# Earlier loading of the expert value tables, and a finer hand-over of the last routing-table block between the router and the dense expert pass

A Trainium2 kernel in Tile, reviewed for correctness before it was run.

## The reference

~~~python
import math
import jax
import jax.numpy as jnp
from jax import lax
import numpy as np
D_MODEL = 1024
BATCH = 1
SEQ = 512
DEPTH = 2
GRID_W = 64
CTX_LEN = 256
SSM_WIDTH = D_MODEL // 4
SSM_GROUP = 16
SSM_GROUPS = SSM_WIDTH // SSM_GROUP
SSM_STATE = 64
SSM_DT_MIN = 1e-3
SSM_DT_MAX = 1e-1
SSM_RE_MAX = -1e-4
DIFF_HEADS = D_MODEL // 256
DIFF_DH = 64
DIFF_WIDTH = DIFF_HEADS * 2 * DIFF_DH
NA_HEADS = D_MODEL // 256
NA_DH = 64
NA_WIDTH = NA_HEADS * NA_DH
NA_WIN_H = 8
NA_WIN_W = 16
ATTN_BLOCK = 128
ROPE_THETA = 10000.0
ROPE_FREQS = DIFF_DH // 4
IN_SPLITS = (SSM_WIDTH, DIFF_WIDTH, DIFF_WIDTH, DIFF_WIDTH, NA_WIDTH, NA_WIDTH, NA_WIDTH, D_MODEL, D_MODEL, D_MODEL)
IN_WIDTH = sum(IN_SPLITS)
PEER_HEADS = 8
PEER_NKEYS = 128
PEER_EXPERTS = PEER_NKEYS ** 2
PEER_DHALF = 128
PEER_TOPK = 16
PEER_CHUNK = 128
RMS_EPS = 1e-6
NEG_INF = -1e30
kernel_name = 'hybrid_s5_diffattn_natten_peer'
def rmsnorm(x, g):
    xf = x.astype(jnp.float32)
    y = xf * lax.rsqrt(jnp.mean(xf * xf, axis=-1, keepdims=True) + RMS_EPS)
    return (y * g.astype(jnp.float32)).astype(x.dtype)
def rope_half(x, ang):
    f = ang.shape[-1]
    cos = jnp.cos(ang).astype(x.dtype)
    sin = jnp.sin(ang).astype(x.dtype)
    x1, x2 = x[..., :f], x[..., f:]
    return jnp.concatenate([x1 * cos - x2 * sin, x2 * cos + x1 * sin], axis=-1)
def rope_2d(x, ang_r, ang_c):
    half = x.shape[-1] // 2
    return jnp.concatenate([rope_half(x[..., :half], ang_r), rope_half(x[..., half:], ang_c)], axis=-1)
def _lin_combine(e1, e2):
    a1, b1 = e1
    a2, b2 = e2
    return a1 * a2, a2 * b1 + b2
def ssm_discretise(lam_re, lam_im, log_step, b_re, b_im):
    lam = lax.complex(jnp.minimum(lam_re.astype(jnp.float32), SSM_RE_MAX), lam_im.astype(jnp.float32))
    lam_dt = lam * jnp.exp(log_step.astype(jnp.float32))[:, None]
    lam_bar = jnp.exp(lam_dt)
    b = lax.complex(b_re.astype(jnp.float32), b_im.astype(jnp.float32))
    b_bar = ((lam_bar - 1.0) / lam)[..., None] * b
    return lam_dt, lam_bar, b_bar
def ssm_scan(u, lam_bar, b_bar, reverse):
    bu = jnp.einsum('blgp,gnp->blgn', u.astype(jnp.complex64), b_bar)
    a = jnp.broadcast_to(lam_bar, (1, u.shape[1]) + lam_bar.shape)
    _, s = lax.associative_scan(_lin_combine, (a, bu), reverse=reverse, axis=1)
    return s
def ssm_glu(y, glu_w, dtype):
    bn, length = y.shape[:2]
    z = jax.nn.gelu(y.reshape(bn, length, SSM_WIDTH)).astype(dtype) @ glu_w
    val, gate = jnp.split(z, 2, axis=-1)
    return val * jax.nn.sigmoid(gate)
def ssm_mixer(u_lat, u_ctx, lam_re, lam_im, log_step, b_re, b_im, c_re, c_im, d, glu_w, with_ctx):
    bn, length, _ = u_lat.shape
    ul = u_lat.astype(jnp.float32).reshape(bn, length, SSM_GROUPS, SSM_GROUP)
    uc = u_ctx.astype(jnp.float32).reshape(bn, u_ctx.shape[1], SSM_GROUPS, SSM_GROUP)
    dd = d.astype(jnp.float32).reshape(SSM_GROUPS, SSM_GROUP)
    y_lat = dd * ul
    y_ctx = dd * uc if with_ctx else None
    for direction, reverse in ((0, False), (1, True)):
        lam_dt, lam_bar, b_bar = ssm_discretise(lam_re[direction], lam_im[direction], log_step[direction],
                                                b_re[direction], b_im[direction])
        cm = lax.complex(c_re[direction].astype(jnp.float32), c_im[direction].astype(jnp.float32))
        s_ctx = ssm_scan(uc, lam_bar, b_bar, reverse)
        s0 = s_ctx[:, 0] if reverse else s_ctx[:, -1]
        steps = (jnp.arange(length, 0, -1) if reverse else jnp.arange(1, length + 1)).astype(jnp.float32)
        carry = jnp.exp(lam_dt[None] * steps[:, None, None])
        s_lat = ssm_scan(ul, lam_bar, b_bar, reverse) + carry[None] * s0[:, None]
        y_lat = y_lat + jnp.einsum('blgn,gpn->blgp', s_lat, cm).real
        if with_ctx:
            y_ctx = y_ctx + jnp.einsum('blgn,gpn->blgp', s_ctx, cm).real
    out_lat = ssm_glu(y_lat, glu_w, u_lat.dtype)
    out_ctx = ssm_glu(y_ctx, glu_w, u_lat.dtype) if with_ctx else None
    return out_lat, out_ctx
def diff_attend(q, k, v, lam):
    bn, nh, _, lq, dh = q.shape
    nb = lq // ATTN_BLOCK
    qb = jnp.moveaxis(q.reshape(bn, nh, 2, nb, ATTN_BLOCK, dh), 3, 0)
    scale = dh ** -0.5
    def block(qi):
        s = jnp.einsum('bhmqd,bhmkd->bhmqk', qi, k).astype(jnp.float32) * scale
        p = jax.nn.softmax(s, axis=-1)
        a = (p[:, :, 0] - lam * p[:, :, 1]).astype(v.dtype)
        return jnp.einsum('bhqk,bhkd->bhqd', a, v)
    o = lax.map(block, qb)
    return jnp.moveaxis(o, 0, 2).reshape(bn, nh, lq, v.shape[-1])
def diff_mixer(q_lat, k_lat, v_lat, q_ctx, k_ctx, v_ctx, lam_qk, subln_g, lam_init, ang_r, ang_c, with_ctx):
    def qk_heads(t):
        return t.reshape(t.shape[0], t.shape[1], DIFF_HEADS, 2, DIFF_DH).transpose(0, 2, 3, 1, 4)
    def v_heads(t):
        return t.reshape(t.shape[0], t.shape[1], DIFF_HEADS, 2 * DIFF_DH).transpose(0, 2, 1, 3)
    def finish(o):
        o = rmsnorm(o, subln_g) * (1.0 - lam_init)
        return o.transpose(0, 2, 1, 3).reshape(o.shape[0], o.shape[2], DIFF_WIDTH)
    lq = lam_qk.astype(jnp.float32)
    lam = jnp.exp(jnp.sum(lq[0] * lq[1])) - jnp.exp(jnp.sum(lq[2] * lq[3])) + lam_init
    ql = rope_2d(qk_heads(q_lat), ang_r, ang_c)
    kl = rope_2d(qk_heads(k_lat), ang_r, ang_c)
    kc = qk_heads(k_ctx)
    vc = v_heads(v_ctx)
    k_all = jnp.concatenate([kc, kl], axis=3)
    v_all = jnp.concatenate([vc, v_heads(v_lat)], axis=2)
    out_lat = finish(diff_attend(ql, k_all, v_all, lam))
    out_ctx = finish(diff_attend(qk_heads(q_ctx), kc, vc, lam)) if with_ctx else None
    return out_lat, out_ctx
def dense_attend(q, k, v):
    s = jnp.einsum('bhqd,bhkd->bhqk', q, k).astype(jnp.float32) * q.shape[-1] ** -0.5
    p = jax.nn.softmax(s, axis=-1).astype(v.dtype)
    return jnp.einsum('bhqk,bhkd->bhqd', p, v)
def na_mixer(q_lat, k_lat, v_lat, q_ctx, k_ctx, v_ctx, rpb, with_ctx):
    bn, length, _ = q_lat.shape
    rows = length // GRID_W
    kh = min(NA_WIN_H, rows)
    def grid_heads(t):
        return t.reshape(bn, rows, GRID_W, NA_HEADS, NA_DH).transpose(0, 3, 1, 2, 4)
    def seq_heads(t):
        return t.reshape(bn, t.shape[1], NA_HEADS, NA_DH).transpose(0, 2, 1, 3)
    qg, kg, vg = grid_heads(q_lat), grid_heads(k_lat), grid_heads(v_lat)
    kc, vc = seq_heads(k_ctx), seq_heads(v_ctx)
    row_idx = np.clip(np.arange(rows) - kh // 2, 0, rows - kh)[:, None] + np.arange(kh)[None, :]
    kw = kg[:, :, row_idx].reshape(bn, NA_HEADS, rows, kh * GRID_W, NA_DH)
    vw = vg[:, :, row_idx].reshape(bn, NA_HEADS, rows, kh * GRID_W, NA_DH)
    cols = np.arange(GRID_W)
    col_start = np.clip(cols - NA_WIN_W // 2, 0, GRID_W - NA_WIN_W)
    col_ok = (cols[None, :] >= col_start[:, None]) & (cols[None, :] < col_start[:, None] + NA_WIN_W)
    mask = np.broadcast_to(col_ok[:, None, :], (GRID_W, kh, GRID_W)).reshape(GRID_W, kh * GRID_W)
    dr_idx = row_idx - np.arange(rows)[:, None] + NA_WIN_H - 1
    dc_idx = np.clip(cols[None, :] - cols[:, None] + NA_WIN_W - 1, 0, 2 * NA_WIN_W - 2)
    bias = rpb[:, dr_idx[:, None, :, None], dc_idx[None, :, None, :]].reshape(NA_HEADS, rows, GRID_W, kh * GRID_W)
    scale = NA_DH ** -0.5
    s_loc = jnp.einsum('bhrqd,bhrkd->bhrqk', qg, kw).astype(jnp.float32) * scale + bias.astype(jnp.float32)
    s_loc = jnp.where(mask, s_loc, NEG_INF)
    s_ctx = jnp.einsum('bhrqd,bhkd->bhrqk', qg, kc).astype(jnp.float32) * scale
    p = jax.nn.softmax(jnp.concatenate([s_loc, s_ctx], axis=-1), axis=-1).astype(vg.dtype)
    nloc = kh * GRID_W
    o = (jnp.einsum('bhrqk,bhrkd->bhrqd', p[..., :nloc], vw)
         + jnp.einsum('bhrqk,bhkd->bhrqd', p[..., nloc:], vc))
    out_lat = o.transpose(0, 2, 3, 1, 4).reshape(bn, length, NA_WIDTH)
    out_ctx = None
    if with_ctx:
        oc = dense_attend(seq_heads(q_ctx), kc, vc)
        out_ctx = oc.transpose(0, 2, 1, 3).reshape(bn, q_ctx.shape[1], NA_WIDTH)
    return out_lat, out_ctx
def merge_branches(y_ssm, y_diff, y_na, g_ssm, g_diff, g_na, w_br_ssm, w_br_diff, w_br_na, w_out):
    m = (jax.nn.sigmoid(g_ssm) * (y_ssm @ w_br_ssm)
         + jax.nn.sigmoid(g_diff) * (y_diff @ w_br_diff)
         + jax.nn.sigmoid(g_na) * (y_na @ w_br_na))
    return m @ w_out
def peer_ffn(h, wq, subkeys, u_tab, v_tab):
    bn, length, dm = h.shape
    nc = length // PEER_CHUNK
    hc = h.reshape(bn, nc, PEER_CHUNK, dm).transpose(1, 0, 2, 3)
    def chunk(hb):
        q = (hb @ wq).reshape(bn, PEER_CHUNK, PEER_HEADS, 2, PEER_DHALF)
        s = jnp.einsum('bchxd,hxnd->bchxn', q, subkeys).astype(jnp.float32)
        sv, si = lax.top_k(s, PEER_TOPK)
        cand = (sv[..., 0, :, None] + sv[..., 1, None, :]).reshape(bn, PEER_CHUNK, PEER_HEADS, PEER_TOPK * PEER_TOPK)
        cidx = (si[..., 0, :, None] * PEER_NKEYS + si[..., 1, None, :]).reshape(bn, PEER_CHUNK, PEER_HEADS, PEER_TOPK * PEER_TOPK)
        best, pos = lax.top_k(cand, PEER_TOPK)
        eidx = jnp.take_along_axis(cidx, pos, axis=-1)
        g = jax.nn.softmax(best, axis=-1).astype(hb.dtype)
        act = jax.nn.gelu(jnp.einsum('bchkd,bcd->bchk', u_tab[eidx], hb))
        return jnp.einsum('bchk,bchkd->bcd', g * act, v_tab[eidx])
    out = lax.map(chunk, hc)
    return out.transpose(1, 0, 2, 3).reshape(bn, length, dm)
def setup_inputs(seed: int = 0) -> dict:
    key = jax.random.key(seed)
    ks = jax.random.split(key, 32)
    f32 = jnp.float32
    def nrm(k, shape, scale):
        return jax.random.normal(k, shape, f32) * scale
    G, N, P = SSM_GROUPS, SSM_STATE, SSM_GROUP
    n_idx = jnp.arange(N, dtype=f32)
    return {
        'x': nrm(ks[0], (BATCH, SEQ, D_MODEL), 1.0),
        'c': nrm(ks[1], (BATCH, D_MODEL), 1.0),
        'ctx': nrm(ks[2], (BATCH, CTX_LEN, D_MODEL), 1.0),
        'c_ctx': nrm(ks[3], (D_MODEL,), 1.0),
        'ada_w': nrm(ks[4], (DEPTH, D_MODEL, 6 * D_MODEL), 0.5 * D_MODEL ** -0.5),
        'ada_b': nrm(ks[5], (DEPTH, 6 * D_MODEL), 0.01),
        'norm1_g': 1.0 + nrm(ks[6], (DEPTH, D_MODEL), 0.01),
        'norm2_g': 1.0 + nrm(ks[7], (DEPTH, D_MODEL), 0.01),
        'w_in': nrm(ks[8], (DEPTH, D_MODEL, IN_WIDTH), D_MODEL ** -0.5),
        'ssm_lambda_re': -0.5 + nrm(ks[9], (DEPTH, 2, G, N), 0.01),
        'ssm_lambda_im': math.pi * n_idx + nrm(ks[10], (DEPTH, 2, G, N), 0.01),
        'ssm_log_step': jax.random.uniform(ks[11], (DEPTH, 2, G), f32, math.log(SSM_DT_MIN), math.log(SSM_DT_MAX)),
        'ssm_b_re': nrm(ks[12], (DEPTH, 2, G, N, P), (2 * P) ** -0.5),
        'ssm_b_im': nrm(ks[13], (DEPTH, 2, G, N, P), (2 * P) ** -0.5),
        'ssm_c_re': nrm(ks[14], (DEPTH, 2, G, P, N), (2 * N) ** -0.5),
        'ssm_c_im': nrm(ks[15], (DEPTH, 2, G, P, N), (2 * N) ** -0.5),
        'ssm_d': nrm(ks[16], (DEPTH, SSM_WIDTH), 1.0),
        'ssm_glu_w': nrm(ks[17], (DEPTH, SSM_WIDTH, 2 * SSM_WIDTH), SSM_WIDTH ** -0.5),
        'diff_lambda': nrm(ks[18], (DEPTH, 4, DIFF_DH), 0.1),
        'diff_subln_g': 1.0 + nrm(ks[19], (DEPTH, 2 * DIFF_DH), 0.01),
        'na_rpb': nrm(ks[20], (DEPTH, NA_HEADS, 2 * NA_WIN_H - 1, 2 * NA_WIN_W - 1), 0.02),
        'w_br_ssm': nrm(ks[21], (DEPTH, SSM_WIDTH, D_MODEL), SSM_WIDTH ** -0.5),
        'w_br_diff': nrm(ks[22], (DEPTH, DIFF_WIDTH, D_MODEL), DIFF_WIDTH ** -0.5),
        'w_br_na': nrm(ks[23], (DEPTH, NA_WIDTH, D_MODEL), NA_WIDTH ** -0.5),
        'w_out': nrm(ks[24], (DEPTH, D_MODEL, D_MODEL), D_MODEL ** -0.5),
        'peer_wq': nrm(ks[25], (DEPTH, D_MODEL, PEER_HEADS * 2 * PEER_DHALF), D_MODEL ** -0.5),
        'peer_subkeys': nrm(ks[26], (DEPTH, PEER_HEADS, 2, PEER_NKEYS, PEER_DHALF), PEER_DHALF ** -0.5),
        'peer_u': nrm(ks[27], (DEPTH, PEER_EXPERTS, D_MODEL), D_MODEL ** -0.5),
        'peer_v': nrm(ks[28], (DEPTH, PEER_EXPERTS, D_MODEL), 0.5),
        'final_norm_g': 1.0 + nrm(ks[29], (D_MODEL,), 0.01),
    }
def reference(x, c, ctx, c_ctx, ada_w, ada_b, norm1_g, norm2_g, w_in, ssm_lambda_re, ssm_lambda_im,
              ssm_log_step, ssm_b_re, ssm_b_im, ssm_c_re, ssm_c_im, ssm_d, ssm_glu_w, diff_lambda,
              diff_subln_g, na_rpb, w_br_ssm, w_br_diff, w_br_na, w_out, peer_wq, peer_subkeys, peer_u,
              peer_v, final_norm_g):
    length = x.shape[1]
    t = jnp.arange(length)
    freqs = ROPE_THETA ** (-jnp.arange(ROPE_FREQS, dtype=jnp.float32) / ROPE_FREQS)
    ang_r = (t // GRID_W).astype(jnp.float32)[:, None] * freqs
    ang_c = (t % GRID_W).astype(jnp.float32)[:, None] * freqs
    split_idx = [int(i) for i in np.cumsum(IN_SPLITS)[:-1]]
    x_lat, x_ctx = x, ctx
    for l in range(DEPTH):
        with_ctx = l < DEPTH - 1
        lam_init = 0.8 - 0.6 * math.exp(-0.3 * l)
        m_lat = (jax.nn.silu(c) @ ada_w[l] + ada_b[l])[:, None, :]
        m_ctx = jax.nn.silu(c_ctx) @ ada_w[l] + ada_b[l]
        sh1, sc1, g1, sh2, sc2, g2 = jnp.split(m_lat, 6, axis=-1)
        csh1, csc1, cg1, csh2, csc2, cg2 = jnp.split(m_ctx, 6, axis=-1)
        h_lat = rmsnorm(x_lat, norm1_g[l]) * (1.0 + sc1) + sh1
        h_ctx = rmsnorm(x_ctx, norm1_g[l]) * (1.0 + csc1) + csh1
        pl = jnp.split(h_lat @ w_in[l], split_idx, axis=-1)
        pc = jnp.split(h_ctx @ w_in[l], split_idx, axis=-1)
        ys_l, ys_c = ssm_mixer(pl[0], pc[0], ssm_lambda_re[l], ssm_lambda_im[l], ssm_log_step[l],
                               ssm_b_re[l], ssm_b_im[l], ssm_c_re[l], ssm_c_im[l], ssm_d[l], ssm_glu_w[l], with_ctx)
        yd_l, yd_c = diff_mixer(pl[1], pl[2], pl[3], pc[1], pc[2], pc[3], diff_lambda[l], diff_subln_g[l],
                                lam_init, ang_r, ang_c, with_ctx)
        yn_l, yn_c = na_mixer(pl[4], pl[5], pl[6], pc[4], pc[5], pc[6], na_rpb[l], with_ctx)
        mix_l = merge_branches(ys_l, yd_l, yn_l, pl[7], pl[8], pl[9],
                               w_br_ssm[l], w_br_diff[l], w_br_na[l], w_out[l])
        x_lat = x_lat + g1 * mix_l
        h2 = rmsnorm(x_lat, norm2_g[l]) * (1.0 + sc2) + sh2
        x_lat = x_lat + g2 * peer_ffn(h2, peer_wq[l], peer_subkeys[l], peer_u[l], peer_v[l])
        if with_ctx:
            mix_c = merge_branches(ys_c, yd_c, yn_c, pc[7], pc[8], pc[9],
                                   w_br_ssm[l], w_br_diff[l], w_br_na[l], w_out[l])
            x_ctx = x_ctx + cg1 * mix_c
            h2c = rmsnorm(x_ctx, norm2_g[l]) * (1.0 + csc2) + csh2
            x_ctx = x_ctx + cg2 * peer_ffn(h2c, peer_wq[l], peer_subkeys[l], peer_u[l], peer_v[l])
    return rmsnorm(x_lat, final_norm_g)
_drawn_inputs = setup_inputs
def setup_inputs(seed=0):
    import zlib
    import numpy as np
    out = dict(_drawn_inputs(seed))
    spreads = {}
    factors = {'ada_b': 2.911,
     'norm1_g': 8.0,
     'norm2_g': 4.249,
     'ssm_lambda_re': 200.0,
     'ssm_lambda_im': 30.032,
     'ssm_log_step': 92.312,
     'ssm_b_re': 36.2,
     'ssm_b_im': 39.528,
     'ssm_c_re': 108.408,
     'ssm_c_im': 102.52,
     'diff_subln_g': 8.0,
     'na_rpb': 8.0,
     'final_norm_g': 200.0}
    for name, (base, spread) in spreads.items():
        noise = np.random.default_rng([zlib.crc32(name.encode()), seed]).standard_normal(out[name].shape)
        drawn = base * np.exp(spread * noise) if base else spread * noise
        out[name] = jnp.asarray(drawn.astype(out[name].dtype))
    for name, factor in factors.items():
        out[name] = (out[name] * factor).astype(out[name].dtype)
    return out
~~~

## The kernel before

This version passed the check below.

Parts that the change does not touch are left out, as marked.

~~~python
import math
from contextlib import ExitStack, contextmanager
from itertools import zip_longest
import numpy as np
import concourse.bass as bass
from concourse import mybir
F32 = mybir.dt.float32
F32R = mybir.dt.float32r
F16 = mybir.dt.float16
I32 = mybir.dt.int32
U32 = mybir.dt.uint32
AF = mybir.ActivationFunctionType
ALU = mybir.AluOpType
AX = mybir.AxisListType
PSUM = bass.MemoryType.PSUM
DRAM = bass.MemoryType.DRAM
DEPTH, D, NT = 2, 1024, 768
LCTX, LLAT = 256, 512
SG, SN, SP = 16, 64, 16
CH, NC = 8, 96
EPS = 1e-6
MAGIC = 12582912.0
GSCALE = 16384.0
STAIRS = [(0, 1, 16, 0), (1, 2, 8, 16), (2, 3, 5, 24), (3, 4, 4, 29), (4, 5, 3, 33), (5, 8, 2, 36), (8, 16, 1, 42)]
PAIRS = 50
LAST = 4
AHEAD = 4
ROWS = 5
GROW = 5
LAG = 4
PY = 2.0
GATHER = (0.9, 0.6)
class Pieces:
    def __init__(self, tiles):
        self.tiles = tiles
    def __getitem__(self, at):
        p, k, *c = at
        return self.tiles[k // 4][(p, k % 4, *c)]
class Net:
# ... lines 40 to 55 left out
    def setup(self, es):
        tc, nc = self.tc, self.nc
        self.const = es.enter_context(tc.tile_pool(name="const", bufs=1))
        self.dram = es.enter_context(tc.tile_pool(name="dram", bufs=1, space=DRAM))
        c = self.const
        self.ident = c.tile([128, 128], F32, name="ident")
        self.dma(self.ident, self.a["eye"])
        self.iota = c.tile([128, 128], F32, name="iota")
        self.dma(self.iota, self.a["iota"])
        self.starts = c.tile([128, 16], F32, name="starts")
        self.dma(self.starts, self.a["starts"])
        self.sel = c.tile([5, 2], F32, name="sel")
        self.dma(self.sel, self.a["sel"])
        self.iota2 = c.tile([128, 128, 2], F16, name="iota2")
        nc.vector.tensor_copy(self.iota2, self.iota.unsqueeze(2).to_broadcast([128, 128, 2]))
        self.ones = c.tile([128, 128], F32, name="ones")
        nc.vector.memset(self.ones, 1.0)
        self.acol = [c.tile([128, 48, 2], F32, name=f"acol{l}") for l in range(DEPTH)]
        self.nscale = [[c.tile([128, 8, 2], F32, name=f"nscale{l}{j}") for j in range(2)] for l in range(DEPTH)]
        d = self.dram
        self.xs = d.tile([6, 128, D], F32, name="xs")
        self.arow = [d.tile([2, 6 * D], F32, name=f"arow{l}") for l in range(DEPTH)]
        self.ybuf = [d.tile([8, 128, NT], F32, name=f"ybuf{l}") for l in range(DEPTH)]
        self.qd = [[d.tile([128, 2, NT], F32, name=f"qd{l}{u}") for u in range(3)] for l in range(DEPTH)]
        self.kd = [[d.tile([128, 2, NT], F32, name=f"kd{l}{u}") for u in range(3)] for l in range(DEPTH)]
        self.vd = [[d.tile([128, 2, 6, 128], F32, name=f"vd{l}{u}") for u in range(3)] for l in range(DEPTH)]
        self.lam = [c.tile([128, 1], F32, name=f"lam{l}") for l in range(DEPTH)]
        self.subg = [c.tile([128, 1], F32, name=f"subg{l}") for l in range(DEPTH)]
        self.gbuf = [d.tile([8, 128, 3, NT], F32, name=f"gbuf{l}") for l in range(DEPTH)]
        self.gd = [d.tile([16, 128, 128, 32], F32, name=f"gd{l}") for l in range(DEPTH)]
        self.actd = [d.tile([128, 128, 512], F32, name=f"actd{l}") for l in range(DEPTH)]
        self.hn = [d.tile([128, 8, 128], F32, name=f"hn{i}") for i in range(6)]
        self.sbt = [d.tile([128, SG, 2, 128], F32, name=f"sbt{l}") for l in range(DEPTH)]
        self.scb = [d.tile([128, SG, 2, 128], F32, name=f"scb{l}") for l in range(DEPTH)]
        self.smz = [d.tile([16, SG, 240], F32, name=f"smz{l}") for l in range(DEPTH)]
        self.srot = [d.tile([128, SG, 3, NC], F32, name=f"srot{l}") for l in range(DEPTH)]
    def ps1(self, tag):
        if isinstance(self.banks[tag], str):
            tag = self.banks[tag]
        return self.banks[tag].tile([128, 512], F32, name=tag)
    def pool(self, name, bufs=1, side="left"):
        return self.tc.tile_pool(name=name, bufs=bufs, side=side, reuse_waits="tile")
    def ps2(self):
        return self.banks["stay"].tile([128, D], F32, name="stay")
# ... lines 100 to 116 left out
    @staticmethod
    def at(price, g):
        for c in g:
            yield price * c
    @contextmanager
    def psum(self, **banks):
        with ExitStack() as es:
            self.banks = {k: n if isinstance(n, str) else es.enter_context(
                self.tc.tile_pool(name=k, bufs=n, space=PSUM, reuse_waits="tile")) for k, n in banks.items()}
# ... lines 126 to 131 left out
    def row(self):
        return self.sp.tile([128, D], F32, name="raw", bufs=self.nraw)
    def chunk(self, ap, kind=""):
        n = ap.shape[-1]
        raw = self.row()
        hi = self.sp.tile([128, n], F32R, name="hi" + kind, bufs=self.npart[kind])
        self.dma(raw, ap)
        lo = self.sp.tile([128, n], F32R, name="lo" + kind, bufs=self.npart[kind])
        self.split(raw, hi, lo)
        return hi, lo
    def wchunk(self, ap):
        parts = [self.chunk(ap[:, k:k + 4].rearrange("p k n -> p (k n)")) for k in (0, 4)]
        return [Pieces([t[i].rearrange("p (k n) -> p k n", k=4) for t in parts]) for i in range(2)]
    def silu_c(self):
        nc, c = self.nc, self.const
        cc = c.tile([128, 8, 2], F32, name="cc")
        self.dma(cc, self.a["cc"])
        sc = c.tile([128, 8, 2], F32, name="sc")
        nc.scalar.activation(sc, cc, AF.Silu)
        self.csf = c.tile([128, 8, 4], F32, name="csf")
        nc.vector.memset(self.csf, 0.0)
        nc.vector.tensor_copy(self.csf[:, :, 0:2], sc)
        self.cst = c.tile([128, 8, 4], F32R, name="cst")
        nc.scalar.copy(self.cst[:, :, 0:2], sc)
        nc.vector.tensor_sub(self.cst[:, :, 2:4], sc, self.cst[:, :, 0:2].bitcast(F32))
    def ada_chunk(self, l, j, p, whole):
        nc = self.nc
        ps = self.ps1("mm")
        if whole:
            for k in (0, 4):
                w = p.tile([128, 4, 256], F32, name="adaw", bufs=4)
# ... lines 163 to 169 left out
        rows = p.tile([5, 256], F32, name="rows")
        self.dma(rows[4:5], self.a["ada_b"][l, None, 256 * j:256 * j + 256])
        nc.scalar.copy(rows[:4], ps[:4, :256])
        def spread():
# ... lines 174 to 177 left out
            if j // 4 in (2, 5):
                pr = self.ps1("mm")
                nc.tensor.matmul(pr[:2, :256], self.sel, rows, start=True, stop=True)
                r2 = p.tile([2, 256], F32, name="r2")
# ... lines 182 to 188 left out
    def norm_scale(self, l, which):
        nc, p = self.nc, self.const
        g = p.tile([128, 8], F32, name=f"ng{l}{which}")
        self.dma(g, self.a["norm_g"][l, which])
        s = self.nscale[l][which]
        at = 8 if which == 0 else 32
        nc.vector.scalar_tensor_tensor(
            s, self.acol[l][:, at:at + 8], 1.0, g.unsqueeze(2).to_broadcast([128, 8, 2]), op0=ALU.add, op1=ALU.mult)
    def cmul(self, o, x, y, t, neg=False):
        v = self.nc.vector
# ... lines 199 to 207 left out
    def exps(self, x, p, name, shape):
        v = self.nc.vector
        def t(n, dt=F32):
            return p.tile(shape, dt, name=f"{name}_{n}")
# ... lines 212 to 229 left out
    def half_angle(self, b, p, shape):
        v = self.nc.vector
        def t(n):
            return p.tile(shape, F32, name=f"ha_{n}")
# ... lines 234 to 256 left out
    def ssm_prep(self, l, p):
        nc, v = self.nc, self.nc.vector
        n = [0]
        def t(shape=(128, SG), name=None, bufs=1):
            n[0] += 1
            return p.tile(list(shape), F32, name=name or f"s{n[0]}", bufs=bufs)
# ... lines 263 to 346 left out
        H = 4
# ... lines 348 to 422 left out
    def root(self, x, scratch, p):
        ss = p.tile([128, 1], F32, name="nss", bufs=4)
# ... lines 425 to 427 left out
    def rsqrt(self, x, p, shape, name, bufs=None):
        v = self.nc.vector
        r = p.tile(shape, I32, name=name, bufs=bufs)
        t = p.tile(shape, F32, name=name + "t", bufs=bufs)
# ... lines 432 to 457 left out
    def ssm(self, l, p):
        nc, v = self.nc, self.nc.vector
        w = self.wchunk(self.a["w_in"][l, 0])
        ut = p.tile([128, 2, NT], F32, name="ut", tag="ut", bufs=1)
# ... lines 462 to 465 left out
        u = p.tile([NC, SG, CH, SP], F32, name="u", tag="u", bufs=1)
        for t in range(0, CH, 2):
            ps = self.ps1("sm")
            for y in range(2):
                for h in range(2):
                    at = 256 * y + 128 * h
                    nc.tensor.transpose(ps[:NC, at:at + 128], ut[:, h, t + y::CH], self.ident)
            yield 1.0
            nc.scalar.copy(u[:, :, t:t + 2].rearrange("c g t q -> c t g q"), ps[:NC].rearrange("c (t g q) -> c t g q", t=2, g=SG))
        yg = p.tile([NC, CH, 2 * 128], F32, name="yg", bufs=1)
        G = 2
        for g0 in range(0, SG, G):
            gs = slice(g0, g0 + G)
            bt = p.tile([128, G, 2, 128], F32, name="sbt_l")
            self.dma(bt, self.sbt[l][:, gs])
            cb = p.tile([128, G, 2, 128], F32, name="scb_l")
            self.dma(cb, self.scb[l][:, gs])
            rot = p.tile([128, G, 3, NC], F32, name="rot_l")
            self.dma(rot, self.srot[l][:, gs])
            ki = p.tile([128, G, 128], F32, name="ki")
            for t in range(CH):
                self.dma(ki[16 * t:16 * t + 16], self.smz[l][:, gs, 16 * (7 - t):16 * (7 - t) + 128])
            uc = p.tile([128, G, NC], F32, name="uc")
# ... lines 489 to 492 left out
            x = p.tile([128, 2, G, NC], F32, name="sx")
# ... lines 494 to 502 left out
            z = p.tile([128, 2, G, NC], F32, name="sz")
            tm = p.tile([128, G, NC], F32, name="st")
            self.cmul([z[:, 0], z[:, 1]], [x[:, 0], x[:, 1]], [rot[:, :, 1], rot[:, :, 2]], tm)
            rr = p.tile([128, 2, G * NC], F32, name="sr")
            rho = p.tile([128, G * NC], F32, name="srho", tag="st1")
# ... lines 508 to 511 left out
            s = p.tile([128, 2, G, NC], F32, name="ss")
# ... lines 513 to 516 left out
            for i in range(2):
                t1 = p.tile([128, G, NC], F32, name="st1")
                t2 = p.tile([128, G, NC], F32, name="st2")
# ... lines 520 to 532 left out
            y = self.gelu2(ps[:NC, :128 * G], p.tile([NC, G * 128], F32, name="ygs", tag="sz"))
# ... lines 534 to 536 left out
        gh = p.tile([128, 2, NT], F32R, name="ygh", tag="ut", bufs=1)
        gl = p.tile([128, 2, NT], F32R, name="ygl", tag="u", bufs=1)
        for h in range(2):
            for t in range(0, CH, 4):
# ... lines 541 to 547 left out
                yield 2.0
        wh, wl = [w.rearrange("p (k n) -> p k n", k=2) for w in self.chunk(self.a["glu_w"][l].rearrange("p k n -> p (k n)"))]
        for t0, n in self.ranges(l):
            for o in range(2):
                def half(j):
                    q = self.ps1("sm")
                    c = slice(128 * j, 128 * j + 128)
                    self.mm3(q[:, :n], lambda k: (wh[:, k, c], wl[:, k, c]),
                             lambda k: (gh[:, k, t0:t0 + n], gl[:, k, t0:t0 + n]), 2)
                    return q[:, :n]
                y = p.tile([128, 512], F32, name="ssy", tag="sbt_l")
# ... lines 559 to 563 left out
    def att_consts(self, l, p):
        nc, v = self.nc, self.nc.vector
        init = 0.8 - 0.6 * math.exp(-0.3 * l)
        dl = p.tile([128, 4, 64], F32, name="dl", tag="ropet", bufs=1)
        self.dma(dl, self.a["diff_lambda"][l])
        v.tensor_mul(dl[:, 0::2], dl[:, 0::2], dl[:, 1::2])
        ds = p.tile([128, 2], F32, name="ds", bufs=1)
# ... lines 571 to 575 left out
        self.rope_tab = p.tile([128, 4, 2, 64], F32, name="rope", bufs=1)
        self.dma(self.rope_tab, self.a["rope"])
    def rope(self, o, ps, j, p):
# ... lines 579 to 581 left out
        t = p.tile([128, 256], F32, name="ropet", bufs=1)
# ... lines 583 to 590 left out
    def project(self, l, unit, p):
        nc = self.nc
        first = 2 if l == DEPTH - 1 else 0
        if unit < 2:
            for dst, at, i0 in ((self.qd, 1, first), (self.kd, 3, 0)):
                w = self.wchunk(self.a["w_in"][l, at + unit])
                def turned(i, tok):
                    pt = self.ps1("mm")
                    for h in range(2):
                        nc.tensor.transpose(pt[:, 128 * h:128 * h + 128], tok[:, 128 * h:128 * h + 128], self.ident)
                    out = p.tile([128, 512], F32, name="qkv", bufs=2)
# ... lines 602 to 604 left out
                for i in range(i0, 6):
# ... lines 606 to 608 left out
                    tok = p.tile([128, 256], F32, name="tok", tag="o", bufs=2)
# ... lines 610 to 617 left out
        else:
            for dst, at, scale in ((self.qd, 7, 0.125), (self.kd, 8, 1.0)):
                w = self.wchunk(self.a["w_in"][l, at])
                for t0, n in self.ranges(l if at == 7 else 0):
                    for h in range(2):
                        out = p.tile([128, 512], F32, name="qkv", bufs=2)
# ... lines 624 to 627 left out
        for i in range(6):
            out = p.tile([128, 512], F32, name="qkv", bufs=2)
# ... lines 630 to 632 left out
    def heads(self, l, u, q0, nq, nk, p):
        nc, v = self.nc, self.nc.vector
        maps = []
        for m in range(2):
            r = slice(64 * m, 64 * m + 64)
            kr = p.tile([128, nk], F32, name="kr")
            qr = p.tile([128, nq], F32, name="qr")
# ... lines 640 to 642 left out
            kh = p.tile([128, nk], F32R, name="kh", bufs=2)
            kl = p.tile([128, nk], F32R, name="kl", bufs=2)
            nc.scalar.copy(kh, kr)
            v.tensor_sub(kl, kr, kh.bitcast(F32))
            q = p.tile([128, nq], F32R, name="q", bufs=2)
# ... lines 648 to 650 left out
        vr = p.tile([128, nk // 128, 128], F32, name="vr")
        self.dma(vr, self.vd[l][u // 2][:, u % 2, :nk // 128])
        vh, vl = [p.tile([128, nk // 128, 128], F32R, name=n) for n in ("vh", "vl")]
        self.split(vr, vh, vl)
        return maps, vh, vl
    def scores(self, parts, at, n):
        q, kh, kl = parts
        t = slice(at, at + 128)
        mm = self.nc.tensor.matmul
        r = []
# ... lines 661 to 667 left out
    def softmax(self, parts, scale, p, name):
        nc, v = self.nc, self.nc.vector
        mx = p.tile([128, 2], F32, name="mx", bufs=2)
        for i, (sc, _, _) in enumerate(parts):
            v.reduce_max(mx[:, i:i + 1], sc, axis=AX.X)
        nb = p.tile([128, 1], F32, name="nb", bufs=2)
        if len(parts) == 2:
            v.tensor_scalar(nb, mx[:, 0:1], mx[:, 1:2], -scale, op0=ALU.max, op1=ALU.mult)
        else:
            v.tensor_single_scalar(nb, mx[:, 0:1], -scale, op=ALU.mult)
        e = p.tile([128, parts[-1][2]], F32, name=name, bufs=2)
        z = p.tile([128, 2], F32, name=name + "z", bufs=2)
        for i, (sc, c0, c1) in enumerate(parts):
            nc.scalar.activation(e[:, c0:c1], sc, AF.Exp, bias=nb, scale=scale, accum_out=z[:, i:i + 1])
        if len(parts) == 2:
            v.tensor_add(z[:, 0:1], z[:, 0:1], z[:, 1:2])
        v.reciprocal(z[:, 0:1], z[:, 0:1])
# ... lines 685 to 692 left out
    def diff(self, l, u, q0, nq, nk, p):
# ... lines 694 to 697 left out
        def rest(g, a):
# ... lines 699 to 701 left out
            sq = p.tile([128, 256], F32, name="osq")
            nc.scalar.activation(sq, ps[:, :256], AF.Square)
            o = p.tile([128, 256], F32, name="o", bufs=2)
# ... lines 705 to 709 left out
            ms = p.tile([128, 2], F32, name="oms")
            v.tensor_scalar(ms, pm[:, :2], 1.0 / 128, EPS, op0=ALU.mult, op1=ALU.add)
            rs = self.rsqrt(ms, p, [128, 2], "ors")
            dg = p.tile([128, 256], F32, name="odg", tag="osq")
# ... lines 714 to 745 left out
    def turning(self, e, n, a, y, p):
        if not a:
            a.extend(p.tile([128, n // 128, 256], F32R, name=x) for x in ("ah", "al"))
        self.turn(e, n, *a, slice(y, y + 128))
        yield
    def na(self, l, u, q0, nq, nk, p):
# ... lines 752 to 755 left out
        def rest(g, r, a):
# ... lines 757 to 759 left out
            o = p.tile([128, 256], F32, name="o", bufs=2)
# ... lines 761 to 763 left out
        for m in range(2):
            h = 2 * (u - 4) + m
            if q0 >= LCTX:
                bias = p.tile([128, 14 * 64], F32, name="bias")
# ... lines 768 to 792 left out
    def gates(self, l, p):
        nc = self.nc
        for b in range(3):
            for j in range(4):
                w = self.wchunk(self.a["w_in"][l, 10 + 4 * b + j])
                for t0, n in self.ranges(l):
                    for h in range(2):
                        g = p.tile([128, 512], F32, name="gate", bufs=2)
                        nc.scalar.activation(g[:, :n], self.proj_t(w, h, t0, n, "gt"), AF.Tanh, scale=0.5)
                        self.dma(self.gbuf[l][2 * j + h, :, b, t0:t0 + n], g[:, :n])
                        yield 5.2 * n / 512
    def merge(self, l, x, t0, n, p, own, rows, ph=None):
        nc, v = self.nc, self.nc.vector
        ts = slice(t0, t0 + n)
        mh, ml = [p.tile([128, 8, n], F32R, name=a, bufs=1) for a in ("mh", "ml")]
        yh, yl = [(ph or p).tile([128, 8, n], F32R, name=a, tag="h2" + a[1], bufs=1) for a in ("yh", "yl")]
        for k in range(8):
            t = p.tile([128, n], F32, name="yt")
# ... lines 811 to 813 left out
        for j in range(4):
            w = self.wchunk(self.a["w_br"][l, j])
            for h in range(2):
                c = slice(128 * h, 128 * h + 128)
                g = p.tile([128, 3, n], F32, name="g3")
# ... lines 819 to 830 left out
        for r in sorted({1 if i < 2 else 0 for i in tiles}):
            gate[r] = p.tile([128, D], F32, name=f"g1{r}", bufs=1)
            self.dma(gate[r], self.arow[l][r:r + 1, 2 * D:3 * D].to_broadcast([128, D]))
        xt = {}
        for i in tiles:
            xt[i] = p.tile([128, D], F32, name=f"x{i - tiles[0]}", bufs=1)
            self.dma(xt[i], x[i])
        ss = p.tile([128, len(tiles), 4], F32, name="ss", bufs=1)
        h2 = None
        for j in range(4):
            w = self.wchunk(self.a["w_out"][l, j])
            c = slice(256 * j, 256 * j + 256)
            for i in reversed(tiles):
# ... lines 844 to 847 left out
                d = p.tile([128, 256], F32, name="d")
                v.scalar_tensor_tensor(d, ps[:, :256], 0.5, gate[1 if i < 2 else 0][:, c], op0=ALU.mult, op1=ALU.mult)
                v.tensor_add(xt[i][:, c], xt[i][:, c], d)
                sq = p.tile([128, 256], F32, name="sq")
# ... lines 852 to 858 left out
    def onward(self, l, pair, ss, h2, c0, rows, p):
        nc, v = self.nc, self.nc.vector
        r = 1 if pair[0][0] < 2 else 0
        ms = p.tile([128, 2], F32, name="nss")
# ... lines 863 to 865 left out
        tmp = p.tile([128, 8, 256], F32, name="ntmp", bufs=1)
        for y, (i, x) in enumerate(pair):
            yt = p.tile([128, D], F32, name="ny")
# ... lines 869 to 881 left out
    def start(self, l, p):
        nc, v = self.nc, self.nc.vector
        xt = p.tile([128, 8, NT], F32, name="xt", bufs=1)
        def units():
            x = p.tile([128, 6, D], F32, name="x6", bufs=1)
            ss = p.tile([128, 6], F32, name="ss6", bufs=1)
            for i in range(6):
                self.dma(x[:, i], self.a["x"][i])
                y = p.tile([128, D], F32, name="ny")
# ... lines 891 to 894 left out
            for i in range(6):
                xn = p.tile([128, D], F32, name="ny")
# ... lines 897 to 903 left out
        yield from self.weave((self.modulation(l, range(8), p, True), 24.0), (units(), 24.0))
        def parts():
            for g in range(3):
                t = slice(256 * g, 256 * g + 256)
# ... lines 908 to 910 left out
                yield 8.0
        yield from self.weave((parts(), 16.0), (self.modulation(l, range(8, 24), p, True), 48.0))
    def modulation(self, l, js, p, whole=False):
        spread = None
# ... lines 915 to 921 left out
    def top16(self, s, n, vals, idx, p, name):
        v = self.nc.vector
        s2 = p.tile([128, n], F32, name=name)
# ... lines 925 to 929 left out
    def chosen(self, l, c0, n, h2, got, p):
        nc = self.nc
        for y in range(n // 128):
            got.append((p.tile([128, 8, 2, 16], F32, name=f"sv{y}", bufs=1), p.tile([128, 8, 2, 16], U32, name=f"si{y}", bufs=1)))
        for h in range(8):
            w = self.wchunk(self.a["peer_wq"][l, h])
            sk = p.tile([128, 2, 128], F32, name="sk")
            self.dma(sk, self.a["subkeys"][l, :, 2 * h:2 * h + 2])
            qt = p.tile([128, 2, n], F32, name="pqt")
# ... lines 939 to 945 left out
            for y in range(n // 128):
# ... lines 947 to 950 left out
                s = p.tile([128, 256], F32, name="ps_s")
# ... lines 952 to 955 left out
    def route(self, l, sv, si, p, picks=None, at=None):
        nc, v = self.nc, self.nc.vector
        cand = p.tile([128, 8, PAIRS], F32, name="cand", bufs=1)
# ... lines 959 to 962 left out
        best = p.tile([128, 8, 16], F32, name="best", bufs=1)
        pos = p.tile([128, 8, 16], U32, name="pos", bufs=1)
# ... lines 965 to 969 left out
        cols = p.tile([128, 3, 128], F32, name="cols", bufs=1)
        pf = p.tile([128, 128], F32, name="pf", bufs=1)
        v.tensor_copy(pf, pos.rearrange("p h k -> p (h k)"))
        sf = p.tile([128, 8, 2, 16], F32, name="sf", bufs=1)
        v.tensor_copy(sf, si)
        key = p.tile([128, 8, 16], F32, name="key", bufs=1)
        thr = self.starts[:, None, :].to_broadcast([128, 8, 16])
        v.scalar_tensor_tensor(key, thr, 256.0, sf[:, :, 0], op0=ALU.mult, op1=ALU.add)
        step = p.tile([128, 8, 16], F32, name="step", bufs=1)
        v.tensor_copy(step[:, :, 0:1], key[:, :, 0:1])
        v.tensor_sub(step[:, :, 1:], key[:, :, 1:], key[:, :, :15])
        yield 1.00
        val = p.tile([128, 128], F32, name="val", tag="pos", bufs=1)
        def lookup(out, x, against, table, op):
            for h in range(0, 8, 2):
                sh = [128, 2, 16, 16]
                eq = p.tile(sh, F32, name="eq")
                v.tensor_tensor(eq, x[:, 16 * h:16 * h + 32].rearrange("p (h k) -> p h k", h=2).unsqueeze(3).to_broadcast(sh),
                                against[:, None, None, :].to_broadcast(sh), op=op)
                v.tensor_tensor(eq, eq, table[:, h:h + 2][:, :, None, :].to_broadcast(sh), op=ALU.mult)
                v.tensor_reduce(out[:, 16 * h:16 * h + 32].rearrange("p (h k) -> p h k", h=2), eq, axis=AX.X, op=ALU.add)
                yield 1.30
        yield from lookup(val, pf, self.starts, step, ALU.is_ge)
        vi = p.tile([128, 128], I32, name="vi", tag="step", bufs=1)
        v.tensor_copy(vi, val)
        v.tensor_single_scalar(vi, vi, 8, op=ALU.arith_shift_right)
        first = p.tile([128, 128], F32, name="first", tag="key", bufs=1)
        v.tensor_copy(first, vi)
        v.scalar_tensor_tensor(cols[:, 0], first, -256.0, val, op0=ALU.mult, op1=ALU.add)
        v.tensor_sub(pf, pf, first)
        yield 1.00
        yield from lookup(cols[:, 1], pf, self.iota[:, :16], sf[:, :, 1], ALU.is_equal)
        gs = cols[:, 2].rearrange("p (h k) -> p h k", h=8)
        v.tensor_tensor(gs, best, best[:, :, 0:1].to_broadcast([128, 8, 16]), op=ALU.subtract)
        nc.scalar.activation(gs, gs, AF.Exp)
        z = p.tile([128, 8], F32, name="gz")
        v.reduce_sum(z, gs, axis=AX.X)
        v.reciprocal(z, z)
        v.tensor_mul(gs, gs, z.unsqueeze(2).to_broadcast([128, 8, 16]))
        if picks is not None:
            rows, weight = picks
            nc.scalar.copy(weight, cols[:, 2])
            v.scalar_tensor_tensor(val, cols[:, 0], 128.0, cols[:, 1], op0=ALU.mult, op1=ALU.add)
            v.tensor_single_scalar(rows, val, float(128 * 128 * l), op=ALU.add)
            yield 2.00
            return
        ps = self.ps1("mm")
        for x in range(3):
            nc.tensor.transpose(ps[:, 128 * x:128 * x + 128], cols[:, x], self.ident)
        ij = p.tile([128, 2, 128], F16, name="ij", bufs=1)
        nc.scalar.copy(ij, ps[:, :256].rearrange("p (a b) -> p a b", a=2))
        gh = p.tile([128, 128], F16, name="gh", bufs=1)
        nc.scalar.activation(gh, ps[:, 256:384], AF.Copy, scale=GSCALE)
        gl = p.tile([128, 128], F16, name="gl", bufs=1)
        v.scalar_tensor_tensor(gl, ps[:, 256:384], GSCALE, gh, op0=ALU.mult, op1=ALU.subtract)
        yield 2.00
        sh = [128, 4, 128, 2]
        iota = self.iota2[:, None].to_broadcast(sh)
        def over(x, t):
            return x[:, t:t + 8].rearrange("p (a b) -> p a b", b=2).unsqueeze(2).to_broadcast(sh)
        def table(b, t0, st, oj, og, ol):
            for q in range(0, 8, 4):
                ps = self.ps1("mm")
                for z in range(4):
                    o = ps[:, 128 * z:128 * z + 128]
                    a, y = divmod(q + z, 2)
                    nc.tensor.matmul(o, oj[:, a, :, y], og[:, a, :, y], start=True, stop=False)
                    nc.tensor.matmul(o, oj[:, a, :, y], ol[:, a, :, y], start=False, stop=True)
                nc.scalar.activation(st[:, :, t0 + q:t0 + q + 4].rearrange("p i t -> p t i"),
                                     ps.rearrange("p (t i) -> p t i", t=4), AF.Copy, scale=1.0 / GSCALE)
            if t0 == 24:
                nc.scalar.dma_start(self.gd[l][at + b], st)
        last = None
        for b in range(4):
            st = p.tile([128, 128, 32], F32, name="gst", tag="gst")
            for t0 in range(0, 32, 8):
                t = 32 * b + t0
                oi, oj, og = [p.tile(sh, F16, name=n, bufs=3) for n in ("oi", "oj", "og")]
                v.tensor_tensor(oj, iota, over(ij[:, 1], t), op=ALU.is_equal)
                v.tensor_tensor(oi, iota, over(ij[:, 0], t), op=ALU.is_equal)
                v.tensor_tensor(og, oi, over(gh, t), op=ALU.mult)
                v.tensor_tensor(oi, oi, over(gl, t), op=ALU.mult)
                if last is not None:
                    table(*last)
                last = b, t0, st, oj, og, oi
                yield 2.40
        table(*last)
    def gathered(self, l, halves, rows, picks, p):
        nc, v = self.nc, self.nc.vector
        steps = [(y, table, j) for y in halves for table in ("u_rows", "v_rows") for j in range(128)]
        ahead = []
        def fetch(y, table, j):
            t = p.tile([128, D], F32, name="grow", bufs=GROW)
            d = nc.gpsimd.indirect_dma_start(out=t, out_offset=None, in_=self.a[table],
                                             in_offset=bass.IndirectOffsetOnAxis(ap=picks[y][0][:, j:j + 1], axis=0))
            if self.pace is not None:
                self.tc.add_manual_dep(d.ins, self.pace.ins.name, mybir.DependencyInfo(
                    mybir.DependencyClass.Sync, mybir.DependencyReason.DATA), reason="no faster than the tables")
            ahead.append(t)
        for k, (y, table, j) in enumerate(steps):
            for step in steps[LAG if k else 0:][k:k + 1 if k else LAG + 1]:
                fetch(*step)
            h, t = rows[y], ahead.pop(0)
            if table == "u_rows":
                if j == 0:
                    u = p.tile([128, 128], F32, name="gu")
                v.scalar_tensor_tensor(t, t, 1.0, h, op0=ALU.mult, op1=ALU.mult, accum_out=u[:, j:j + 1])
                if j == 127:
                    w = p.tile([128, 128], F32, name="gw")
                    nc.scalar.activation(w, u, AF.Gelu_apprx_tanh)
                    v.tensor_mul(w, w, picks[y][1])
            elif j == 0:
                v.tensor_scalar_mul(h, t, w[:, :1])
            else:
                v.scalar_tensor_tensor(h, t, w[:, j:j + 1], h, op0=ALU.mult, op1=ALU.add)
            yield 1.0
    def hidden_units(self, l, i, h2, n):
        uh, ul = [t.rearrange("p (k j) -> p k j", k=8) for t in
                  self.chunk(self.a["peer_u"][l, i].rearrange("p k j -> p (k j)"))]
        ps = self.ps1("s")
        c = slice(512 - n, 512)
        self.mm3(ps[:, :n], lambda k: (uh[:, k], ul[:, k]), lambda k: (h2[0][:, k, c], h2[1][:, k, c]), 8)
        return ps[:, :n]
    def early(self, l, h2, n, p):
        for i in range(128):
            act = p.tile([128, 512], F32, name="eact", bufs=3)
            self.nc.scalar.activation(act[:, :n], self.hidden_units(l, i, h2, n), AF.Gelu_apprx_tanh)
            self.nc.scalar.dma_start(self.actd[l][i, :, :n], act[:, :n])
            yield 1.0
    def experts(self, l, n, p, ends, fill, cost):
        nc, v = self.nc, self.nc.vector
        nh = n // 128
        stay = [self.ps2() for _ in range(nh)]
        parts = {}
        spent = 0.0
        def block(i):
            if i % 8 == 0:
                self.gt = p.tile([128, 4 * nh, 8, 32], F32, name="gt")
                self.dma(self.gt, self.gd[l][16 - 4 * nh:, :, i:i + 8].rearrange("b j i t -> j b i t"))
            act = p.tile([128, n], F32, name="act", bufs=3)
            self.dma(act, self.actd[l][i, :, :n])
            w = p.tile([128, n], F32, name="w")
            v.tensor_mul(w.rearrange("p (b t) -> p b t", t=32), act.rearrange("p (b t) -> p b t", t=32), self.gt[:, :, i % 8])
            wh, wl = [p.tile([128, n], F32R, name=a, bufs=LAST + 2) for a in ("wh", "wl")]
            self.split(w, wh, wl)
            parts[i] = (wh, wl, *self.chunk(self.a["peer_v"][l, i], "v"))
        def sums(i, x):
            ps, t = stay[x], slice(128 * x, 128 * x + 128)
            cs = [slice(512 * s, 512 * s + 512) for s in range(2)]
            wh, wl, vh, vl = parts[i]
            for c in cs:
                nc.tensor.matmul(ps[:, c], wh[:, t], vh[:, c], start=i == 0, stop=False)
                nc.tensor.matmul(ps[:, c], wh[:, t], vl[:, c], start=False, stop=False)
            for c in cs:
                m = nc.tensor.matmul(ps[:, c], wl[:, t], vh[:, c], start=False, stop=i == 127)
            return m
        marks = [None] * AHEAD
        for i in range(128 - LAST):
            block(i)
            for x in range(nh):
                m = sums(i, x)
            marks.append(m)
            self.pace = marks.pop(0)
            while fill is not None and spent < cost * (i + 1) / (128 - LAST):
                c = next(fill, None)
                if c is None:
                    fill = None
                else:
                    spent += c
        for _ in fill or ():
            pass
        for i in range(128 - LAST, 128):
            block(i)
        for x in range(nh):
            for i in range(128 - LAST, 128):
                sums(i, x)
            ends(x, stay[x])
    def finish(self, l, i, acc, to):
        v, p = self.nc.vector, self.sp
        r = 0 if i > 1 else 1
        if r not in self.gate:
            self.gate[r] = self.row()
            self.dma(self.gate[r], self.arow[l][r:r + 1, 5 * D:6 * D].to_broadcast([128, D]))
        x = self.row()
        self.dma(x, self.xs[i])
        v.tensor_mul(to, acc, self.gate[r])
        v.tensor_add(to, to, x)
        if l < DEPTH - 1:
            self.dma(self.xs[i], to)
        else:
            if "f" not in self.gate:
                self.gate["f"] = self.row()
                self.dma(self.gate["f"], self.a["final_g"].to_broadcast([128, D]))
            v.tensor_scalar_mul(x, to, self.root(to, x, p))
            v.tensor_mul(x, x, self.gate["f"])
            self.dma(self.out[i - 2], x)
    def renew(self, l, i, x):
        h = self.row().rearrange("p (k t) -> p k t", k=8)
        self.normed_tile(x, self.row(), h, 0 if i > 1 else 1, self.nscale[l + 1][0], self.acol[l + 1][:, 0:8], self.sp)
        self.dma(self.hn[i], h)
    def hidden(self, ph):
        self.hh = ph.tile([128, 8, NT], F32R, name="hh")
        self.hl = ph.tile([128, 8, NT], F32R, name="hl")
    def front(self, l):
        kinds = range(l, 2)
        with ExitStack() as right, ExitStack() as left:
            self.hidden(right.enter_context(self.pool("h", side="right")))
            own = right.enter_context(ExitStack())
            if l == 0:
                prep = self.ssm_prep(l, own.enter_context(self.pool("sprep", side="right")))
                with self.psum(mm=3, un=3, sm=2), self.pool("norm", 2) as p:
                    self.drain(self.weave((self.start(l, p), 40.0), (prep, 40.0), lead=True))
            else:
                prep = iter(())
                with self.pool("norm", 2, "right") as p:
                    for i in range(6):
                        t = p.tile([128, 8, 128], F32, name="hn")
# ... lines 1187 to 1205 left out
            pg = left.enter_context(self.pool("gate"))
            with self.stream(3, 4), self.psum(sc=2, mm=3, sm=2, gt=1), self.pool("att") as p:
                self.att_consts(l, p)
                self.drain(self.weave((mixers(p), 500.0 if l == 0 else 450.0), (states(), 300.0 if l == 0 else 200.0),
# ... lines 1210 to 1224 left out
    def layer(self, l):
# ... lines 1226 to 1228 left out
        with self.pool("ga", 1, "right") as pa, ExitStack() as stay:
            rows = {i: pa.tile([128, D], F32, name=f"row{i}") for i in own}
            picks = {i: (pa.tile([128, 128], U32, name=f"pick{i}"), pa.tile([128, 128], F32, name=f"pw{i}")) for i in own}
# ... lines 1232 to 1237 left out
            def routing():
                got = []
                if l == 0:
                    with self.pool("route", 2) as p:
                        yield from self.at(0.4, self.chosen(l, 0, 256, hc, got, p))
                        context.close()
                        for i in own:
                            yield from self.route(l, *got[i], p, picks=picks[i])
                    got = []
                with self.pool("route", 2) as p:
                    def rest():
                        if l == 0:
                            yield from self.chosen(l, 0, 512, h2, got, p)
                        for i in range(2, 6):
                            if i not in own:
                                yield from self.route(l, *got[i - 2], p, at=4 * (i - 2))
                    if l > 0:
                        yield from self.chosen(l, 0, 512, h2, got, p)
# ... lines 1256 to 1258 left out
            with self.pool("h2", 1, "right") as ph, ExitStack() as context:
                hc, h2 = [], []
                def parts(to, pool, n):
                    to.extend(pool.tile([128, 8, n], F32R, name=a) for a in ("h2h", "h2l"))
                    return to
                pc = context.enter_context(self.pool("hc", 1, "right"))
                self.merged(l, rows, lambda: parts(hc, pc, 256), lambda: parts(h2, ph, 512), ph)
                if l > 0:
                    context.close()
# ... lines 1268 to 1276 left out
            with self.psum(stay=n // 128), self.stream(ROWS, 2, LAST + 3), self.pool("ep", 2) as pe:
# ... lines 1278 to 1282 left out
                def ends(x, acc):
                    i = 6 - n // 128 + x
                    to = pe.tile([128, D], F32, name=f"sum{x}", bufs=1)
                    self.finish(l, i, acc, to)
                    if l < DEPTH - 1:
                        late.append((i, to))
                        while late and (x == n // 128 - 1 or x and len(late) > 1):
                            self.renew(l, *late.pop(0))
                self.experts(l, n, pe, ends, beside(), left[0] + 5.0 * len(own))
    def run(self):
# ... lines 1293 to 1315 left out
def layouts(x, c, ctx, c_ctx, ada_w, ada_b, norm1_g, norm2_g, w_in, ssm_lambda_re, ssm_lambda_im,
            ssm_log_step, ssm_b_re, ssm_b_im, ssm_c_re, ssm_c_im, ssm_d, ssm_glu_w, diff_lambda,
            diff_subln_g, na_rpb, w_br_ssm, w_br_diff, w_br_na, w_out, peer_wq, peer_subkeys, peer_u,
            peer_v, final_norm_g):
    cont = np.ascontiguousarray
    def chunks(w):
# ... lines 1322 to 1351 left out
    r["peer_u"] = cont(peer_u.reshape(DEPTH, 128, 128, 8, 128).transpose(0, 1, 4, 3, 2))
    r["peer_v"] = cont(peer_v.reshape(DEPTH, 128, 128, D))
    r["u_rows"] = cont(peer_u.reshape(DEPTH * 128 * 128, D))
    r["v_rows"] = cont(peer_v.reshape(DEPTH * 128 * 128, D))
    r["final_g"] = cont(final_norm_g[None])
    r["eye"] = np.eye(128, dtype=np.float32)
    r["iota"] = cont(np.broadcast_to(np.arange(128, dtype=np.float32), (128, 128)))
    starts = [at + nb * k for a0, a1, nb, at in STAIRS for k in range(a1 - a0)]
    r["starts"] = cont(np.broadcast_to(np.array(starts, np.float32), (128, 16)))
    r["sel"] = np.array([[1, 0], [0, 1], [1, 0], [0, 1], [1, 1]], np.float32)
    return r
def kernel(**inputs):
# ... lines 1364 to 1368 left out
    a = {k[3:]: nc.dram_tensor(k, v.shape, mybir.dt.from_np(v.dtype), kind="ExternalInput").ap() for k, v in arrays.items()}
    out = nc.dram_tensor("out", (4, 128, D), F32, kind="ExternalOutput").ap()
# ... lines 1371 to 1377 left out
~~~

## The change

The dense expert pass should start sooner after routing ends. The value table of each block is now loaded and split three blocks ahead, the first three before any work that depends on the routing. The last routing block is written to DRAM in two pieces, so that the eight expert rows needed first land early. The first read of the table is cut before the last routing block, so that only a small read waits for that last write.

~~~diff
--- before.py
+++ after.py
@@ -1037,9 +1037,11 @@
                     nc.tensor.matmul(o, oj[:, a, :, y], ol[:, a, :, y], start=False, stop=True)
                 nc.scalar.activation(st[:, :, t0 + q:t0 + q + 4].rearrange("p i t -> p t i"),
                                      ps.rearrange("p (t i) -> p t i", t=4), AF.Copy, scale=1.0 / GSCALE)
             if t0 == 24:
-                nc.scalar.dma_start(self.gd[l][at + b], st)
+                cuts = (0, 8, 128) if at + b == 15 else (0, 128)
+                for i, j in zip(cuts, cuts[1:]):
+                    nc.scalar.dma_start(self.gd[l][at + b, :, i:j], st[:, i:j])
         last = None
         for b in range(4):
             st = p.tile([128, 128, 32], F32, name="gst", tag="gst")
             for t0 in range(0, 32, 8):
@@ -1101,19 +1103,28 @@
         nh = n // 128
         stay = [self.ps2() for _ in range(nh)]
         parts = {}
         spent = 0.0
+        def table(i):
+            if i < 128:
+                tables[i] = self.chunk(self.a["peer_v"][l, i], "v")
+        tables = {}
+        for i in range(3):
+            table(i)
         def block(i):
+            table(i + 3)
             if i % 8 == 0:
                 self.gt = p.tile([128, 4 * nh, 8, 32], F32, name="gt")
-                self.dma(self.gt, self.gd[l][16 - 4 * nh:, :, i:i + 8].rearrange("b j i t -> j b i t"))
+                cuts = (0, 4 * nh - 1, 4 * nh) if i == 0 else (0, 4 * nh)
+                for b, e in zip(cuts, cuts[1:]):
+                    self.dma(self.gt[:, b:e], self.gd[l][16 - 4 * nh + b:16 - 4 * nh + e, :, i:i + 8].rearrange("b j i t -> j b i t"))
             act = p.tile([128, n], F32, name="act", bufs=3)
             self.dma(act, self.actd[l][i, :, :n])
             w = p.tile([128, n], F32, name="w")
             v.tensor_mul(w.rearrange("p (b t) -> p b t", t=32), act.rearrange("p (b t) -> p b t", t=32), self.gt[:, :, i % 8])
             wh, wl = [p.tile([128, n], F32R, name=a, bufs=LAST + 2) for a in ("wh", "wl")]
             self.split(w, wh, wl)
-            parts[i] = (wh, wl, *self.chunk(self.a["peer_v"][l, i], "v"))
+            parts[i] = (wh, wl, *tables.pop(i))
         def sums(i, x):
             ps, t = stay[x], slice(128 * x, 128 * x + 128)
             cs = [slice(512 * s, 512 * s + 512) for s in range(2)]
             wh, wl, vh, vl = parts[i]
~~~

## The check

The check is the build for the chip, then a run in the instruction-level simulator with its race detector on. The run must end, and the outputs must be finite and agree with the reference within bounds. The ways it can end:

A. it passes
B. a data race: two accesses to the same memory (SBUF, PSUM or DRAM) that nothing orders, a PSUM bank conflict among them
C. a semaphore race: a wait that different increments can meet, or an increment or clear that is not ordered with a wait and can change what the wait sees
D. deadlock or hang: instructions wait on each other for ever, whether the build finds the cycle, the simulator stops, or the run times out
E. NaN or inf turns up in an output or on the way
F. wrong values: finite, but they differ from the reference by more than the check allows
G. a read of memory that was never written or still holds another tile's data, or an access out of bounds
H. the build refuses the kernel: no space, an operand or instruction that the hardware rules do not allow, or a check of the builder such as low-precision accumulation
I. the chip stops the program with an error

## The review, before the run

**Value-table slots (`hiv`, `lov`).** This is the ring whose use changes most. `self.stream(ROWS, 2, LAST + 3)` appears to give the "v" kind 7 slots; the body of `stream` is not shown.
- `table(i + 3)` in `block(i)` is the (i+3)-th allocation, so it needs the slot of table i-4.
- In the main loop, `sums(i-4)` is emitted before `block(i)`. The live tables are i to i+3, four of seven.
- In the tail, `block(124)` loads table 127, which needs the slot of table 120, already summed. `block(125)` to `block(127)` ask for 128 to 130, and `if i < 128` stops them. Tables 124 to 127 are then live together, four of seven.
- Every slot request is therefore met by a reader that stands earlier in the code.

**Bookkeeping of `tables`.** Entries 0 to 2 are filled before the loop and entry i+3 by block i. `tables.pop(i)` therefore finds each of 0 to 127 exactly once. `tables = {}` is executed before the first call. The helper `table` in `experts` does not collide with the `table` nested in `route`.

**Raw rows (`raw`, 5 slots).** Each chunk holds one row until its split.
- Before the first block's other work, four rows are requested, and each is freed by a split that depends on no routing result.
- `finish` and `renew` draw from the same tag: a held gate row (in the last layer also a held row for `final_g`), then `x`, or a scratch row and `h`. That is about three live rows, as before.
- A table row waits only for its `hiv`/`lov` slot, that is for sums seven blocks back. Those sums depend on tables whose raw rows come earlier in the code.
- The paced gathers wait on `self.pace`, a matmul already emitted. No cycle is found.

**Weights `wh`, `wl` (`LAST + 2` = 6).** These are unchanged. Four are live in the tail.

**Write of `gd`.**
- For `at + b == 15`, the cuts (0, 8, 128) give `[128, 8, 32]` and `[128, 120, 32]` on both sides. Together they cover the old range without overlap. The other blocks use the single cut (0, 128).
- Both pieces follow the `t0 == 24` activations that fill the last columns of `st`. Both are readers of `st`, so its slot is not reused before both finish.
- Index 15 is reached with `at` = 12, b = 3, which is row tile 5.

**Read of `gd`.**
- For nh = 4 the first read is blocks 0:15 and then 15:16. For nh = 3, should a latent tile go to the gather path, it is 4:15 and then 15:16. Both match the old range `16 - 4 * nh:`.
- The destination `gt[:, b:e]` has shape `[128, e-b, 8, 32]`, the same as the rearranged source.
- The multiply reads `self.gt[:, :, i % 8]`, which covers both loads, so it must wait for both.
- The read at i = 8 takes rows 8:16, which overlap the second piece of the write and depend on it.

**DRAM ordering.** The Trainium skill's page "DMA: Bandwidth & Descriptors" says that two DMAs on one queue are not ordered and that a reader must wait for the writer's completion. Here `gd` is a pool tile, so the framework tracks its accesses and emits those waits. The two writes interleave by rows of 4096 elements but share no byte. The passing version already makes interleaved writes of this kind into `gbuf`. `gd[l]` is one tile per layer, so no old data is overwritten.

**Early loads into a newly opened pool.** The first three tables may be ready while routing tiles that own the same SBUF are still in use. The pools are opened with `reuse_waits="tile"`, so the first write waits for the previous owner, which always comes earlier in the code.

**Space, PSUM, numerics.** No new tag, larger tile or extra bank appears. nh = 4 still takes 8 banks through `stay`. The matmul order, start flags and split are unchanged, so the sums are the same.

**Least trusted place.** The shared `raw` ring under the new order deserves the least trust, because table chunks compete there with gate rows held across the fill work, and part of that code is not shown. The count above leaves room.

Chances: A 0.89, B 0.02, C 0.01, D 0.03, E 0.005, F 0.01, G 0.01, H 0.02, I 0.005.

Forecast: A

## The result

The version passed the check. It also gave the right result on a Trainium2 chip.

## Which parts matter

Each of these was run through the same check:

- the change without its part at lines 1041 to 1041 (from `nc.scalar.dma_start(self.gd[l][at + b], st)`) of the kernel before: passed the check
- the change without its part at lines 1115 to 1115 (from `parts[i] = (wh, wl, *self.chunk(self.a["peer_v"][l, i], "v"))`) of the kernel before: passed the check

## Why

**Value-table slots.** The thing to check is whether each load that takes a slot stands, in the code, after the reader that frees it. `block(i)` starts with `table(i + 3)`.
- In the main loop, `sums(i-1)` stands before `block(i)` in the code, so in the order of the code only tables i to i+3 are then still to be read. Four slots are enough.
- In the tail, `block(124)` loads table 127 and `if i < 128` stops the later ones. Tables 124 to 127 are live until their last `sums`, which is four again.
- The earlier version also held tables 124 to 127 together, because the tail calls `block` four times before any of their `sums`. It passed, which points to at least four slots but does not prove it, since the scheduler may run ready matmuls earlier than the code has them. The call `self.stream(ROWS, 2, LAST + 3)` suggests seven, though the body of `stream` is left out.

By this count, seven slots would allow a distance of 6 (not run). At a distance of 7, `table(i + 7)` would stand first in code and wait for the slot of table i. That slot's reader, `sums(i)`, stands after it in the code, so the load would depend on the scheduler running the rest of block i ahead of it (not run).

**Raw rows.** Each table passes through one of the `raw` rows, which its split frees. A split may wait for a `hiv`/`lov` slot, but that slot's `sums` stand earlier in code and use tables whose raw rows were filled earlier. The wait points backwards only. The gate rows and scratch rows in `finish` and `renew` are as many as before.

**Pairing of tables and weights.** `tables` is filled for 0, 1, 2 and then i+3, and `tables.pop(i)` takes i. Block i therefore gets the table of block i. Storing the tables under exchanged indices would multiply block i's weights by another block's table and give finite wrong sums (not run). In the run without the change at `parts[i] = ...`, each block again loads its own table and the early loads go unused. It passed, so correctness does not rest on the early load.

**The cut write.** For `at + b == 15` the cuts (0, 8, 128) cover the 128 expert rows once. Both pieces stand after the activations that fill `st` at `t0 == 24`, and both read `st`, so its slot waits for both. The run with the single write passed too. The cut write is thus not needed for the result, and the cut read works with either form.

**The cut read.** With `nh` = 4 the pieces are blocks 0:15 and 15:16; with `nh` = 3 they are 4:15 and 15:16. The multiply reads `self.gt[:, :, i % 8]` over all blocks and so waits for both loads. Cuts that left a block out would leave part of `gt` unwritten, and the simulator fills such memory with NaN or refuses the stale read (not run).

**DRAM order.** `gd` is a tile of the DRAM pool, so the framework orders reads after the writes they overlap. The Trainium skill's page "DMA: Bandwidth & Descriptors" says neither queue nor engine orders two DMAs, only the completion semaphore, so this tracking is what holds.

**Not settled.** No run left out the cut read, the first three loads or the guard alone. Nothing shows how much time the change saves.

## On a chip

The chip run gave the right result, but nothing shown gives its time, so the gain from the earlier loads and the smaller first read is open. For any DMA hand-over, the Trainium skill's page "DMA: Bandwidth & Descriptors" says that only the full completion count means the data has landed.

## The review in hindsight

The forecast was right. The deciding step was the ring count: "The live tables are i to i+3, four of seven", together with the tail, where the guard stops the loads at 127 and "Tables 124 to 127 are then live together". Every request for a value-table slot then has its reader earlier in code, which answers the deadlock suspicion for that ring.

The count could have leaned less on the hidden size of the ring. The review said that `stream` "appears to give the "v" kind 7 slots". The old tail already kept four tables live in code order and passed, which points to at least four slots, and four are all the new order needs.

The review also closed the cut read by working out its bounds for `nh` = 4 and `nh` = 3, and noted that the multiply spans both loads.

One sentence claims more than the page shows: "The pools are opened with `reuse_waits="tile"`". That is visible for `self.pool("ep", 2)`, but the pool that holds the value tables, `self.sp`, seems to be opened inside `stream`, whose body is left out. The conclusion was not harmed.

The place it trusted least, the `raw` ring, held.

## What to carry to other kernels

When a load is moved d trips ahead in a ring of slots, check that the slot it takes belongs to a table whose last reader stands earlier in the code, in the steady loop, before the first trip and in the tail. Where a ring size cannot be read, the most tiles that a passing version held at once in code order is a hint at it, not a proof, because ready work may be reordered. When a transfer is cut in pieces, check that the pieces cover the old range exactly and that each consumer's operand spans every piece whose bytes it uses, so that the framework makes it wait for each of these.
